# A change to a kernel

A Trainium2 kernel in Tile for eight cores. Each change is traced through the code before it is run; then its result is given, and at the end why.

## The inputs

From the reference program:

~~~python
D_MODEL = 1024
BATCH = 1
SEQ = 1024
DEPTH = 2
N_META = 16
N_MIXERS = 2
N_CONV_LAYERS = (DEPTH + 1) // 2
N_GLA_LAYERS = DEPTH // 2
DN_ALPHA = (2 * DEPTH) ** 0.25
DN_BETA = (8 * DEPTH) ** -0.25
LN_EPS = 1e-5
RMS_EPS = 1e-6
CONV_CH = D_MODEL
CONV_TAPS = 31
CONV_IN = 3 * CONV_CH
GLA_HEADS = 4
GLA_DK = D_MODEL // 2
GLA_DV = D_MODEL
GLA_HK = GLA_DK // GLA_HEADS
GLA_HV = GLA_DV // GLA_HEADS
GLA_GATE_RANK = 16
GLA_TAU = 16.0
GLA_CHUNK = 64
GLA_IN = 2 * GLA_DK + 2 * GLA_DV + GLA_GATE_RANK
DEPTH_2 = 1
D_PLE = 256
D_MIX = D_MODEL
ATTN_HEADS = 8
HEAD_DIM = 64
D_ATTN = ATTN_HEADS * HEAD_DIM
POOL_WINDOWS = (2, 4, 8, 16)
POOL_GROUPS = len(POOL_WINDOWS)
D_POOL = D_MIX - D_ATTN
POOL_CH = D_POOL // POOL_GROUPS
D_IN = 3 * D_ATTN + ATTN_HEADS + D_POOL
D_FF = int(math.ceil(8 * D_MODEL / 3 / 256) * 256)
Q_BLOCK = 128
_drawn_inputs = setup_float32
def setup_float32(seed=0):
    out = dict(first_inputs(seed))
    for name, value in second_inputs(seed + 1).items():
        if name != "x":
            out[name + "_2"] = value
    return out
def setup_float32(seed=0):
    import zlib
    import numpy as np
    out = dict(_drawn_inputs(seed))
    spreads = {}
    factors = {'conv_b_in': 8.0,
     'conv_b_dw': 8.0,
     'conv_norm_g': 8.0,
     'conv_norm_b': 8.0,
     'gla_b_a': 8.0,
     'gla_norm_g': 25.161,
     'g_ple_2': 3.591,
     'conv_b_out': 2.79}
    for name, (base, spread) in spreads.items():
        noise = np.random.default_rng([zlib.crc32(name.encode()), seed]).standard_normal(out[name].shape)
        drawn = base * np.exp(spread * noise) if base else spread * noise
        out[name] = __import__('jax').numpy.asarray(drawn.astype(out[name].dtype))
    for name, factor in factors.items():
        out[name] = (out[name] * factor).astype(out[name].dtype)
    return out
def setup_inputs():
    return {k: jnp.asarray(v).astype(jnp.bfloat16) for k, v in setup_float32(0).items()}
~~~

## The kernel

This version passes the check below. Parts that the changes do not touch are left out, as marked.

~~~python
import contextlib
import numpy as np
import ml_dtypes
import concourse.bass as bass
from concourse import mybir
from concourse.libnrt import PhysicalAddress, get_dma_mask_from_physical, logical_to_physical_core_id
BF = mybir.dt.bfloat16
F32 = mybir.dt.float32
ACTF = mybir.ActivationFunctionType
ALU = mybir.AluOpType
AX = mybir.AxisListType
PSUM = bass.MemoryType.PSUM
ALPHA = 4.0 ** 0.25
SEQ8 = ("core_a", "core_b", "hbm")
GROUPS = [list(range(8))]
NM = 16
T1 = 144
KB = 1024
def input_shard_spec():
    return {
        "p_2": (None, None, SEQ8, None),
        "conv_w_dw": (None, None, SEQ8),
        "conv_b_dw": (None, SEQ8),
    }
# ... lines 25 to 49 left out
def kernel(tc, ins, outs):
    with tc.manual_schedule(engines={mybir.EngineType.PE, mybir.EngineType.Activation, mybir.EngineType.SP,
                                    mybir.EngineType.DVE}):
        _body(tc, ins, outs)
def _body(tc, ins, outs):
    nc = tc.nc
    out = outs[0]
    sp, pe, ve, ac, gp = nc.sync, nc.tensor, nc.vector, nc.scalar, nc.gpsimd
# ... lines 58 to 63 left out
    with tc.tile_pool(name="sb", bufs=1) as pool, tc.tile_pool(name="ps", bufs=1, space=PSUM) as pp:
        class Zone:
            def __init__(s, base, size):
                s.base, s.size, s.cur = base, size, 0
            def reset(s, cur=0):
                s.cur = cur
            def t(s, name, shape, dt):
                n = int(np.prod(shape[1:])) * (4 if dt == F32 else 2)
                n = (n + 31) // 32 * 32
                assert s.cur + n <= s.size, (name, s.cur, n, s.size)
                o = s.base + s.cur
                s.cur += n
                return pool.tile(list(shape), dt, name=name, offset=o)
        base = 0
        def zone(size):
            nonlocal base
            z = Zone(base, size)
            base += size
            return z
        ZP = zone(16 * KB)
# ... lines 84 to 87 left out
        ZG = zone(8 * 2816 * 2)
        ZT = zone(212800 - base)
        psn = [0]
        def ps(shape, dt=F32, tag="mm", bufs=5):
            psn[0] += 1
            return pp.tile(list(shape), dt, name=f"ps{psn[0]}", tag=tag, bufs=bufs)
        def pst(shape, dt=F32):
            return ps(shape, dt, tag="st", bufs=2)
        def mm(o, l, r, start, stop):
            pe.matmul(o, l, r, start=start, stop=stop)
        wz = ZP.t("wz", [128, 512], BF)
        ve.memset(wz[:], 0.0)
        wps = pp.tile([128, 512], F32, name="wps", tag="wps", bufs=1)
        def warm(n):
            for _ in range(n):
                mm(wps[:], wz[:, 0:128], wz[:], True, True)
        SYNC = mybir.DependencyInfo(mybir.DependencyClass.Sync, mybir.DependencyReason.SCHED_ONLY)
        wq = []
        smalls = []
        def wload(dst, src_, look=2):
            i = sp.dma_start(out=dst, in_=src_)
            for d_, s_ in smalls[:3]:
                sp.dma_start(out=d_, in_=s_)
            del smalls[:3]
            if len(wq) >= look:
                tc.add_manual_dep(i.ins, wq[-look].ins.name, SYNC, reason="bounded weight loads in flight")
            wq.append(i)
            return i
        def hold(i, trig):
            tc.add_manual_dep(wq[i].ins, trig.ins.name, SYNC, reason="exchange goes first")
        def wcols(dst, src_, lo, hi, step=256, look=2):
            for a in range(lo, hi, step):
                b = min(a + step, hi)
                wload(dst[:, :, a:b], src_[:, :, a:b], look)
        class Exchange:
            def __init__(s, outs_):
                s.stack = contextlib.ExitStack()
                s.cc = s.stack.enter_context(tc.collective(replica_groups=GROUPS, shared_outs=outs_, sems=len(outs_)))
                s.n = 0
            def send(s, dst, src_, **kw):
                sem = s.cc.sems[s.n]
                s.n += 1
                inc = s.cc.remote_dma_broadcast_einops(dst, src_, remote_sem=sem,
                                                       **(kw or {"rearrange": "R p S f -> S p R f"}))
                s.cc.wait_inc(sem, inc, acquire=[dst])
                return s.cc.last_trigger
            def close(s):
                s.stack.close()
# ... lines 136 to 152 left out
        pnames = [("conv_b_out", 0, 8), ("conv_norm_g", 0, 8), ("conv_norm_b", 0, 8), ("post_ln_g", 0, 8),
                  ("post_ln_g", 1, 8), ("post_ln_b", 0, 8), ("post_ln_b", 1, 8), ("gla_norm_g", 0, 2),
                  ("g_mix_pre_2", 0, 8), ("g_attn_grp_2", 0, 4), ("g_pool_grp_2", 0, 4),
                  ("pool_scale_2", 0, 4), ("g_mix_post_2", 0, 8), ("g_ffn_pre_2", 0, 8), ("g_ffn_post_2", 0, 8)]
        pcol = {}
        prows = []
# ... lines 159 to 171 left out
        def xT(k):
            return xTa[:, k, :] if k < 5 else xTb[:, k - 5, :]
        xo_tok = ZG.t("xo_tok", [128, 1024], BF)
        def wi_load(ti):
            return sp.dma_start(out=wi[:, :, ti, :], in_=wsrc[:, :, ti, bass.ds(pid, 1), :].rearrange("p k s c -> p k (s c)"))
        def x_load(i):
            return ac.dma_start(out=x_tok[:, i, :], in_=ins["x"][0, i * 128:(i + 1) * 128, :])
        ac.dma_start(out=idt[:], in_=d_cbf[:, 0:128])
# ... lines 180 to 183 left out
        ac.dma_start(out=meta[:], in_=ins["meta"][:, :])
# ... lines 185 to 203 left out
        for a in range(0, 8, 2):
            wload(cwo[:, a:a + 2, :], csrc[:, a:a + 2, :], 3)
        glw = ZW1.t("glw", [128, 8, 3088], BF)
        glsrc = ins["gla_w_in"][0].rearrange("(k p) n -> p k n", p=128)
        wcols(glw, glsrc, 2816, 3088, 272, 3)
        wcols(glw, glsrc, 512, 1024, 256, 3)
        iv = len(wq)
        wcols(glw, glsrc, 1024, 2048)
        wmk = ZT.t("wmk", [128, 8, 128], BF)
# ... lines 213 to 222 left out
        for a in range(0, 8, 2):
            wload(gwo[:, a:a + 2, :], gosrc[:, a:a + 2, :])
        w2 = ZW2.t("w2", [128, 8, 2056], BF)
        w2src = ins["w_in_2"][0].rearrange("(k p) n -> p k n", p=128)
        wcols(w2, w2src, 1536, 2056, 264)
        iw2 = len(wq)
        wcols(w2, w2src, 0, 1536)
        def xpose(src_rows, nrow):
            t = ps([128, 8, nrow], BF)
            for k in range(8):
                pe.transpose(t[:, k, :], src_rows[:, k * 128:(k + 1) * 128], ident[0:nrow, 0:nrow])
            return t
# ... lines 235 to 237 left out
        def pc(nm, j, k):
            return pT[:, pcol[(nm, j)] + k:pcol[(nm, j)] + k + 1]
        def pcb(nm, j, k0, nk, T):
            c = pcol[(nm, j)] + k0
            return pTb[:, c:c + nk].unsqueeze(2).broadcast_to([128, nk, T])
        GW = 1068
# ... lines 244 to 254 left out
        CH = ((0, 272, 0, 2), (272, 528, 2, 4), (528, 784, 4, 6), (784, 1040, 6, 8))
        ths = [ZG.t(f"th{i}", [128, 272], BF) for i in range(2)]
        def tx(i):
            ta, tb = ps([128, 5, 128], BF), pst([128, 3, 128], BF)
            for k in range(8):
                pe.transpose(ta[:, k, :] if k < 5 else tb[:, k - 5, :], x_tok[:, i, k * 128:(k + 1) * 128], ident)
            ve.tensor_copy(xTa[:, :, NM + i * 128:NM + (i + 1) * 128], ta[:])
            ac.copy(xTb[:, :, NM + i * 128:NM + (i + 1) * 128], tb[:])
        def proj_in(ci, ti):
            lo, hi = CH[ci][0:2]
            pt = ps([128, 512])
            for k in range(8):
                mm(pt[:, 0:hi - lo], wi[:, k, ti, :], xT(k)[:, lo:hi], k == 0, k == 7)
            return pt
        def conv_weights():
            t2 = pst([128, 64], BF)
            pe.transpose(t2[:], prow2[:], ident[0:64, 0:64])
            ve.tensor_copy(pT2[:], t2[:])
            for s in range(4):
                for g in range(4):
                    gp.tensor_copy(wcol[32 * s:32 * s + 32, g, :], pT2[32 * g:32 * g + 32, 4 + s:36:4])
            gp.tensor_tensor(out=Wd[:], in0=eye32.unsqueeze(1).broadcast_to([128, 32, 32]),
                             in1=wcol[:].rearrange("p g j -> p (g j)").unsqueeze(2).broadcast_to([128, 32, 32]),
                             op=ALU.mult)
        def gate(ci, pga, pa):
            lo, hi = CH[ci][0:2]
            w = hi - lo
            th = ths[ci % 2]
            ac.activation(out=th[:, 0:w], in_=pga[:, 0:w], func=ACTF.Sigmoid, bias=pT2[:, 1:2])
            ve.scalar_tensor_tensor(out=glu[:, 31 + lo:31 + hi], in0=pa[:, 0:w], scalar=pT2[:, 0:1], in1=th[:, 0:w],
                                    op0=ALU.add, op1=ALU.mult)
        def shifts(ci):
            lo, hi = CH[ci][0:2]
            ulo, uhi = (lo + 28 if ci else 0), hi + 28
            for g in range(4):
                for s in range(4):
# ... lines 291 to 293 left out
                    if n_ in (3, 8, 13):
                        ac.copy(o, i_)
                    elif n_ in (1, 5, 10, 14):
                        gp.tensor_copy(o, i_)
                    else:
                        ve.tensor_copy(o, i_)
        def conv(ci):
# ... lines 301 to 303 left out
            for j in range(8):
                for g in range(4):
                    mm(pcv[32 * g:32 * g + 32, 0:w], Wd[:, g * 8 + j, :], gs[:, g, lo + 4 * j:hi + 4 * j], j == 0, j == 7)
            off = NM if ci == 0 else 0
            ve.tensor_scalar(out=sc[:, t0:t1, NM:T1], in0=pcv[:, off:w].rearrange("p (s t) -> p s t", t=128),
                             scalar1=pT2[:, 3:4], scalar2=None, op0=ALU.add)
# ... lines 310 to 312 left out
        def z_proj(ci):
            lo, hi, t0, t1 = CH[ci]
            w = hi - lo
            off = NM if ci == 0 else 0
            pz = ps([128, 512])
            for k in range(8):
                mm(pz[:, 0:w], wi[:, k, 2, :], xT(k)[:, lo:hi], k == 0, k == 7)
            ac.activation(out=sz[:, t0:t1, NM:T1], in_=pz[:, off:w].rearrange("p (s t) -> p s t", t=128),
                          func=ACTF.Silu, bias=pT2[:, 2:3])
            if ci == 0:
                ac.activation(out=sz[:, 0, 0:NM], in_=pz[:, 0:NM], func=ACTF.Silu, bias=pT2[:, 2:3])
                ve.tensor_copy(sz[:, 1:8, 0:NM], sz[:, 0:1, 0:NM].broadcast_to([128, 7, NM]))
        warm(8)
        tx(0)
        warm(3)
        tm = xpose(meta, NM)
        ve.tensor_copy(xTa[:, :, 0:NM], tm[:, 0:5, :])
        ve.tensor_copy(xTb[:, :, 0:NM], tm[:, 5:8, :])
        tx(1)
        conv_weights()
        warm(2)
        ga = [None] * 4
        aa = [None] * 4
# ... lines 336 to 392 left out
        ZG.reset()
        def bc(a, k, T):
            return a.unsqueeze(1).broadcast_to([128, k, T])
        def ln_fin(z, nm, pm, pq, h, T, rev=False):
# ... lines 397 to 402 left out
            ve.tensor_tensor(out=var[:], in0=pq[:], in1=ms[:], op=ALU.subtract)
            ve.tensor_scalar(out=var[:], in0=var[:], scalar1=0.0, scalar2=None, op0=ALU.max)
            xc = z.t(nm + "xc", [128, 8, T], BF)
            ve.tensor_tensor(out=xc[:], in0=h, in1=bc(mub[:], 8, T), op=ALU.subtract)
            ac.activation(out=var[:], in_=var[:], func=ACTF.Ln, bias=epst[:, 0:1])
            ac.activation(out=rs[:], in_=var[:], func=ACTF.Exp, scale=-0.5)
            for s in (slice(4, 8), slice(0, 4)) if rev else (slice(0, 4), slice(4, 8)):
                ve.tensor_tensor(out=xc[:, s, :], in0=xc[:, s, :], in1=bc(rs[:], 4, T), op=ALU.mult)
            return xc
        def affine(dst, xc, ks, g, b):
            for k, e in ks:
                gk, bk = g(k), b(k)
                if e is ac:
                    ac.activation(out=dst[:, k, :], in_=xc[:, k, :], func=ACTF.Identity, scale=gk, bias=bk)
                else:
                    e.tensor_scalar(out=dst[:, k, :], in0=xc[:, k, :], scalar1=gk, scalar2=bk, op0=ALU.mult, op1=ALU.add)
        def rms_rs(z, nm, pq, T, scale, dt=BF):
            r = z.t(nm + "rs32", [128, T], F32)
            rs = z.t(nm + "rs", [128, T], dt)
            ac.activation(out=r[:], in_=pq, func=ACTF.Ln, bias=epst[:, 1:2], scale=scale)
            ac.activation(out=rs[:], in_=r[:], func=ACTF.Exp, scale=-0.5)
            return rs
        pm, pq = pst([128, T1]), pst([128, T1])
        sq0 = ZG.t("sq0", [128, 8, T1], BF)
        ve.tensor_tensor(out=sq0[:, 0:5, :], in0=rc[:, 0:5, :], in1=rc[:, 0:5, :], op=ALU.mult)
        ac.activation(out=sq0[:, 5:8, :], in_=rc[:, 5:8, :], func=ACTF.Square)
        warm(4)
        for k in range(8):
            mm(pm[:], onesN, rc[:, k, :], k == 0, k == 7)
        for k in range(8):
            mm(pq[:], onesN, sq0[:, k, :], k == 0, k == 7)
        warm(12)
        xc = ln_fin(ZG, "ln0", pm, pq, rc[:], T1)
        cg = ZG.t("cg", [128, 8, T1], BF)
# ... lines 437 to 452 left out
        for b in range(3):
            c = (3, 3, 2)[b]
            s = slice(b * 3, b * 3 + c)
            ve.tensor_tensor(out=hp[:, s, :], in0=pgs[b][:, 0:c * T1].rearrange("p (m t) -> p m t", t=T1),
                             in1=xres[:, s, :], op=ALU.add)
# ... lines 458 to 460 left out
            for k in range(b * 3, b * 3 + c):
                mm(pq[:], onesN, sq1[:, k, :], k == 0, k == 7)
        xc = ln_fin(ZG, "ln1", pm, pq, hp[:], T1, True)
        h1_off = ZP.base + ZP.cur
        h1 = ZP.t("h1", [128, 8, T1], BF)
        warm(14)
        affine(h1, xc, ((5, gp), (6, ac), (7, ac), (4, ve), (0, ve), (1, ve), (2, ve), (3, ve)),
               lambda k: pc("post_ln_g", 0, k), lambda k: pc("post_ln_b", 0, k))
# ... lines 469 to 472 left out
        for a in range(0, 8, 2):
            wload(w2o[:, a:a + 2, :], osrc[:, a:a + 2, :])
        ZG.reset()
        ZT.cur = keep_zt
# ... lines 477 to 491 left out
        HKS = 128.0 ** -0.5
        def gproj(dst_psum, col):
            for k in range(8):
                mm(dst_psum, glw[:, k, col:col + 128], h1[:, k, NM:T1], k == 0, k == 7)
# ... lines 496 to 498 left out
        for h in range(4):
            mm(pg[:, h * 128:(h + 1) * 128], wa2[:, h * 128:(h + 1) * 128], a1[:, NM:T1], True, True)
        pgm = pst([128, NM])
        mm(pgm[:], wma2[:], a1[:, 0:NM], True, True)
        for q in range(1, 4):
            gproj(pk_[:, q, :], 512 + q * 128)
# ... lines 505 to 507 left out
        bcs = ZG.t("bcs", [128, 512], F32)
        gh = (slice(0, 256), slice(256, 512))
        for h_ in gh:
            ac.activation(out=gl[:, h_], in_=pg[:, h_], func=ACTF.Abs)
# ... lines 512 to 515 left out
        ac.activation(out=glm[:], in_=pgm[:], func=ACTF.Abs)
        ac.activation(out=glm[:], in_=glm[:], func=ACTF.Exp, scale=-1.0)
        ac.activation(out=glm[:], in_=glm[:], func=ACTF.Ln, bias=1.0)
        for h_ in gh:
            ve.scalar_tensor_tensor(out=gx[:, h_], in0=pg[:, h_], scalar=0.0, in1=gl[:, h_], op0=ALU.min,
                                    op1=ALU.subtract)
        for h_ in gh:
# ... lines 523 to 525 left out
        b8 = bcs[:].rearrange("p (c t) -> p c t", t=64)
        ac.copy(qk[:, 4:8, :], pk_[:])
        q_, k_ = qk[:, 0:4, :], qk[:, 4:8, :]
        C = 16 * 80.0
        S16 = 1.0 / 16
        def expf(nm, src_, scale, shape):
            e = ZG.t(nm, shape, BF)
            ac.activation(out=e[:], in_=src_, func=ACTF.Exp, scale=scale)
            return e
        dd = ZG.t("dd", [128, 4, 128], F32)
        e5 = ZG.t("e5", [128, 4, 128], BF)
        kst = ZG.t("kst", [128, 4, 128], BF)
        for h_ in (slice(0, 2), slice(2, 4)):
            ve.tensor_tensor(out=dd[:, h_, :], in0=b4[:, h_, :], in1=b4[:, h_, 127:128].broadcast_to([128, 2, 128]),
                             op=ALU.subtract)
            ac.activation(out=e5[:, h_, :], in_=dd[:, h_, :], func=ACTF.Exp, scale=-S16)
        for h_ in (slice(0, 2), slice(2, 4)):
            ve.tensor_tensor(out=kst[:, h_, :], in0=k_[:, h_, :], in1=e5[:, h_, :], op=ALU.mult)
        dg = ZG.t("dg", [128, 8, 64], F32)
        gp.tensor_tensor(out=dg[:], in0=b8, in1=b8[:, :, 31:32].broadcast_to([128, 8, 64]), op=ALU.subtract)
        dfin = ZG.t("dfin", [128, 4], F32)
        ac.activation(out=dfin[:].unsqueeze(2), in_=b4[:, :, 127:128], func=ACTF.Exp, scale=S16)
        gxm = ZG.t("gxm", [128, NM], F32)
        ve.scalar_tensor_tensor(out=gxm[:], in0=pgm[:], scalar=0.0, in1=glm[:], op0=ALU.min, op1=ALU.subtract)
        bm = ZG.t("bm", [128, NM], F32)
        ve.tensor_tensor_scan(out=bm[:], data0=rmask[:, 1:1 + NM], data1=gxm[:], initial=0.0, op0=ALU.mult, op1=ALU.add)
        dm = ZG.t("dm", [128, NM], F32)
        ve.tensor_scalar(out=dm[:], in0=bm[:], scalar1=bm[:, NM - 1:NM], scalar2=None, op0=ALU.subtract)
        ac.activation(out=dm[:], in_=dm[:], func=ACTF.Exp, scale=-S16)
# ... lines 555 to 562 left out
        for k in range(8):
            mm(pvh[0][:], h1[:, k, NM:T1], glw[:, k, 1024:1536], k == 0, k == 7)
        ac.copy(v[:, 0:512], pvh[0][:])
        for cp in (gp.tensor_copy(wmk[:], glw[:, :, bass.ds(ghid * 128 + 512, 128)]),
                   gp.tensor_copy(wmv[:], glw[:, :, bass.ds(gpid * 128 + 1024, 128)])):
            tc.add_manual_dep(cp.ins, z_sent.ins.name, SYNC, reason="the exchange goes first")
        pkt = ps([128, 4, 128], BF)
        kstT = ZG.t("kstT", [128, 4, 128], BF)
        def v_mm(lo, hi):
            for k in range(lo, hi):
                mm(pvh[1][:], h1[:, k, NM:T1], glw[:, k, 1536:2048], k == 0, k == 7)
        def kst_T(a):
            for h in (a, a + 1):
                pe.transpose(pkt[:, h, :], kst[:, h, :], ident)
            ve.tensor_copy(kstT[:, a:a + 2, :], pkt[:, a:a + 2, :])
# ... lines 578 to 581 left out
        v_mm(6, 8)
        ac.copy(v[:, 512:1024], pvh[1][:])
        ve.tensor_copy(sS2[:, :, :, 128], db)
        ve.tensor_tensor(out=sS2[:, :, :, 129], in0=db, in1=sS2[:, :, :, 128], op=ALU.subtract)
        pmk = pst([128, 256])
        for hh in range(2):
            p_ = ps([128, 512])
            for h in (2 * hh, 2 * hh + 1):
                mm(p_[:, (h % 2) * 256:(h % 2) * 256 + 256], kstT[:, h, :], v[:, h * 256:(h + 1) * 256], True, True)
            (ac.copy if hh else ve.tensor_copy)(sS[:, hh * 4:hh * 4 + 4, 0:128], p_[:].rearrange("p (s e) -> p s e", e=128))
            if hh == 0:
                for k in range(8):
# ... lines 594 to 598 left out
        ve.tensor_tensor(out=kmm[:], in0=pmk[:, 0:NM], in1=dm[:], op=ALU.mult)
        vm = ZG.t("vm", [NM, 128], BF)
        ve.tensor_copy(vm[:], pmk[0:NM, 128:256])
        ve.tensor_scalar(out=dg[:], in0=dg[:], scalar1=C, scalar2=-C, op0=ALU.min, op1=ALU.max)
        e3 = expf("e3", dg[:], -S16, [128, 8, 64])
        df = ZG.t("df", [128, 4, 128], F32)
# ... lines 605 to 619 left out
        ve.tensor_tensor(out=kd[:], in0=k8, in1=e3[:], op=ALU.mult)
        gproj(pq_[:, 1, :], 128)
        psm = pst([128, 128])
        mm(psm[:], kmT[:], vm[:], True, True)
        gproj(pq_[:, 2, :], 256)
        gproj(pq_[:, 3, :], 384)
        ac.activation(out=qk[:, 0:4, :], in_=pq_[:], func=ACTF.Copy, scale=HKS)
# ... lines 627 to 632 left out
        def later(i):
            tc.add_manual_dep(i.ins, qin_i.ins.name, SYNC, reason="not before the GLA queries")
        P = ZT.t("P", [128, 8, 128], F32)
# ... lines 636 to 638 left out
        ve.tensor_tensor(out=dcol[:], in0=rS[:, :, 128], in1=rS[:, :, 129], op=ALU.add)
# ... lines 640 to 642 left out
        for r in range(0, 8, 2):
            ac.copy(sP[:, r:r + 2, :], P[:, r:r + 2, :])
        p_sent = ex.send(rP[:], sP[:])
        hold(iw2 + 2, p_sent)
        ac.preload_act_table_set("silu_and_others")
        qin_i = gp.tensor_tensor(out=qin[:], in0=q_, in1=e1[:], op=ALU.mult)
        tc.add_manual_dep(qin_i.ins, p_sent.ins.name, SYNC, reason="the exchange goes first")
# ... lines 650 to 652 left out
        for hh in range(2):
            p_ = ps([128, 4, 128])
            for q in range(4):
                gproj(p_[:, q, :], 2048 + (hh * 4 + q) * 128)
            ac.activation(out=rg[:, hh * 4:hh * 4 + 4, :], in_=p_[:], func=ACTF.Silu)
        for h in range(4):
            mm(pat[0:64, h, 0:64], kd[:, 2 * h, :], qd[:, 2 * h, :], True, True)
            mm(pat[64:128, h, 64:128], kd[:, 2 * h + 1, :], qd[:, 2 * h + 1, :], True, True)
            mm(pat[0:64, h, 64:128], ko[:, h, :], qo[:, h, :], True, True)
        ac.preload_act_table_set("natural_log_exp_and_others")
        ZW1.reset()
        wu = ZW1.t("wu", [128, 8, 2816], BF)
        usrc = ins["w_ffn_up_2"][0].rearrange("(k p) n -> p k n", p=128)
        iwu = len(wq)
        wcols(wu, usrc, 0, 2816)
        ve.tensor_tensor(out=At[0:64, :, :], in0=pat[0:64, :, :],
                         in1=tri01[0:64].unsqueeze(1).broadcast_to([64, 4, 128]), op=ALU.mult)
        ve.tensor_tensor(out=At[64:128, :, 64:128], in0=pat[64:128, :, 64:128],
                         in1=tri01[64:128, 64:128].unsqueeze(1).broadcast_to([64, 4, 64]), op=ALU.mult)
# ... lines 672 to 679 left out
        pos = [ps([128, 4, 128]) for _ in range(2)]
        warm(2)
        for hv in range(8):
            mm(pos[hv // 4][:, hv % 4, :], rP[:, hv, :], qin[:, hv // 2, :], hv % 4 == 0, False)
        for hh in range(2):
# ... lines 685 to 689 left out
            ve.tensor_tensor(out=og[:, hh * 4:hh * 4 + 4, :], in0=po[:], in1=rg[:, hh * 4:hh * 4 + 4, :], op=ALU.mult)
        warm(3)
        orr = ZG.t("orr", [128, 512], F32)
        ors = ZG.t("ors", [128, 4, 128], BF)
        og2 = og[:].rearrange("p (h two) t -> p h two t", two=2)
        for hh in range(2):
            for h in (2 * hh, 2 * hh + 1):
                for e in range(2):
                    mm(prs[:, h * 128:(h + 1) * 128], ones1, osq[:, 2 * h + e, :], e == 0, e == 1)
            cs_ = slice(hh * 256, hh * 256 + 256)
            ac.activation(out=orr[:, cs_], in_=prs[:, cs_], func=ACTF.Ln, bias=epst[:, 1:2], scale=1.0 / 256)
            ac.activation(out=ors[:, 2 * hh:2 * hh + 2, :].rearrange("p h t -> p (h t)"), in_=orr[:, cs_], func=ACTF.Exp,
                          scale=-0.5)
            ve.tensor_tensor(out=og2[:, 2 * hh:2 * hh + 2, :, :], in0=og2[:, 2 * hh:2 * hh + 2, :, :],
                             in1=ors[:, 2 * hh:2 * hh + 2, :].unsqueeze(2).broadcast_to([128, 2, 2, 128]), op=ALU.mult)
        warm(3)
        hp = ZG.t("hp2", [128, 8, 128], BF)
        sq2 = ZG.t("sq2", [128, 8, 128], BF)
        pieces = ((0, 4), (4, 6), (6, 8))
        pgo = [ps([128, hi - lo, 128]) for lo, hi in pieces]
        pm, pq = pst([128, 128]), pst([128, 128])
        def proj4(p_, w_sb, rhs, nk, m0, k0=0, first=True, last=True, col0=0):
            for q in range(4):
                for k in range(nk):
                    cc = col0 + (m0 + q) * 128
                    mm(p_[:, q, :], w_sb[:, k0 + k, cc:cc + 128], rhs[:, k0 + k, :], first and k == 0 and q == 0,
                       last and k == nk - 1 and q == 3)
        for kh in range(2):
            for i, (lo, hi) in enumerate(pieces):
                for m in range(lo, hi):
                    for k in range(kh * 4, kh * 4 + 4):
                        mm(pgo[i][:, m - lo, :], gwo[:, k, m * 128:(m + 1) * 128], og[:, k, :], k == 0 and m == lo,
                           k == 7 and m == hi - 1)
        for i, (lo, hi) in enumerate(pieces):
            s = slice(lo, hi)
            ve.tensor_tensor(out=hp[:, s, :], in0=pgo[i][:], in1=hres[:, s, :], op=ALU.add)
            ac.activation(out=sq2[:, s, :], in_=hp[:, s, :], func=ACTF.Square)
# ... lines 727 to 730 left out
        ZW4.reset()
        wpg = ZW4.t("wpg", [128, 8, 1024], BF)
        ZT.reset()
        warm(12)
        xc = ln_fin(ZT, "ln2", pm, pq, hp[:], 128)
        h2 = ZP.t("h2", [128, 8, 128], BF)
# ... lines 737 to 745 left out
        ac.activation(out=sqh[:, 0:4, :], in_=h2[:, 0:4, :], func=ACTF.Square)
        h2g = pool.tile([128, 8, 128], BF, name="h2g", offset=h1_off)
# ... lines 748 to 751 left out
        sQK = ZG.t("sQK", [64, 8, 2, 128], BF)
        rQK = ZG.t("rQK", [128, 8, 2, 128], BF)
        sV = ZG.t("sV", [128, 8, 64], BF)
        rV = ZG.t("rV", [128, 8, 64], BF)
# ... lines 756 to 765 left out
        rfl = ZT.t("rfl", [128, 8, 2], BF)
        ex = Exchange([rfl[:], rQK[0:64], rV[:], uh[96:128], rat[:]])
        gp.memset(rQK[64:67, :, 0, :], 1.0)
        later(gp.memset(vA[:, :, 64:128], 1.0))
        pqk = [ps([128, 4, 128]), ps([128, 4, 128])]
        for gi in range(2):
            proj4(pqk[gi], w2, hg2, 4, 0, 0, True, False, col0=gi * 512)
        pss = pst([128, 256])
        for k in range(8):
# ... lines 775 to 778 left out
        for k in range(8):
            mm(pfl[:], hg2[:, k, :], w2[:, k, 1536:1544], k == 0, k == 7)
        proj4(pqk[0], w2, hg2, 4, 0, 4, False, True)
        proj4(pqk[1], w2, hg2, 4, 0, 4, False, True, col0=512)
        rsx = ZT.t("rsx", [128, 129], F32)
        rsb = ZT.t("rsb", [128, 129], F32)
        ac.activation(out=rsx[:], in_=pss[:, 0:129], func=ACTF.Ln, bias=epst[:, 1:2], scale=1.0 / 1024)
        ac.activation(out=rsb[:], in_=rsx[:], func=ACTF.Exp, scale=-0.5)
# ... lines 787 to 790 left out
        ve.scalar_tensor_tensor(out=fx[:], in0=pfl[:], scalar=rtok, in1=bfg[:], op0=ALU.mult, op1=ALU.add)
        ac.activation(out=fa[:], in_=fx[:], func=ACTF.Abs)
        ac.activation(out=fa[:], in_=fa[:], func=ACTF.Exp, scale=-1.0)
        ac.activation(out=fa[:], in_=fa[:], func=ACTF.Ln, bias=1.0)
        def qk_out(gi, par):
            pr = slice(par * 64, par * 64 + 64)
            ve.scalar_tensor_tensor(out=sQK[:, par::2, gi, :], in0=pqk[gi][pr, :, :], scalar=(0.125, 1.0)[gi],
                                    in1=rsb[pr, 0:128].unsqueeze(1).broadcast_to([64, 4, 128]),
                                    op0=ALU.mult, op1=ALU.mult)
        qk_out(0, 0)
        ve.scalar_tensor_tensor(out=fx[:], in0=fx[:], scalar=0.0, in1=fa[:], op0=ALU.min, op1=ALU.subtract)
        ve.tensor_copy(sf[:, :, 0], fx[:])
        ve.tensor_tensor(out=sf[:, :, 1], in0=fx[:], in1=sf[:, :, 0], op=ALU.subtract)
# ... lines 804 to 806 left out
        qk_out(1, 1)
        qk_sent = ex.send(rQK[0:64].rearrange("p r a t -> p r (a t)"), sQK[:].rearrange("p r a t -> p r (a t)"))
        pv_ = ps([128, 512])
        for k in range(8):
            mm(pv_[:], hg2[:, k, :], w2[:, k, 1024:1536], k == 0, k == 7)
        ac.activation(out=sV[:].rearrange("p h d -> p (h d)"), in_=pv_[:], func=ACTF.Copy, scale=rtok)
        hold(iwu + 3, ex.send(rV[:], sV[:]))
        fl = ZT.t("fl", [128, 8], F32)
        fp_ = ZT.t("fp_", [128, 8], F32)
        cs4 = ZT.t("cs4", [128, 8, 4], BF)
        one8 = ZT.t("one8", [128, 8], F32)
        gp.memset(one8[:], 1.0)
        gp.memset(cs4[:, :, 3:4], 1.0)
        ve.tensor_tensor(out=fl[:], in0=rfl[:, :, 0], in1=rfl[:, :, 1], op=ALU.add)
        ve.tensor_tensor_scan(out=fp_[:], data0=one8[:], data1=fl[:], initial=0.0, op0=ALU.mult, op1=ALU.add)
        ve.tensor_tensor(out=fp_[:], in0=fp_[:], in1=fl[:], op=ALU.subtract)
        pcs = pst([128, 8])
        mm(pcs[:], cf[:, 0:128], fl[:], True, False)
        mm(pcs[:], cf[:, 128:256], fp_[:], False, True)
        uT = ZT.t("uT", [128, 512], BF)
        pu_ = ps([128, 512])
        for k in range(4):
            mm(pu_[:], hg2[:, k, :], w2[:, k, 1544:2056], k == 0, k == 7)
        c32 = ZT.t("c32", [128, 8], F32)
        ve.tensor_scalar(out=c32[:], in0=pcs[:], scalar1=-1.0, scalar2=None, op0=ALU.mult)
        for i in range(3):
            ve.tensor_copy(cs4[:, :, i], c32[:])
            if i < 2:
                ve.tensor_tensor(out=c32[:], in0=c32[:], in1=cs4[:, :, i], op=ALU.subtract)
        for k in range(4, 6):
            mm(pu_[:], hg2[:, k, :], w2[:, k, 1544:2056], k == 0, k == 7)
        pcr = ps([128, 1024], BF)
        for r in range(8):
            pe.transpose(pcr[0:4, r * 128:(r + 1) * 128], cs4[:, r, :], ident)
        for k in range(6, 8):
            mm(pu_[:], hg2[:, k, :], w2[:, k, 1544:2056], k == 0, k == 7)
        warm(1)
        ve.tensor_copy(rQK[64:68, 0:4, 1, :], pcr[0:4, 0:512].rearrange("p (r t) -> p r t", t=128))
        ac.copy(rQK[64:68, 4:8, 1, :], pcr[0:4, 512:1024].rearrange("p (r t) -> p r t", t=128))
        ac.activation(out=uT[:], in_=pu_[:], func=ACTF.Copy, scale=rtok)
        uh_sent = ex.send(uh[96:128], uT[96:128, :], repeat="R p f -> S p R f")
        uhs = ZT.t("uhs", [128, 512], BF)
        ucp = gp.tensor_copy(uhs[96:128, :], uh[96:128, bass.ds((gpid + 7) & 7, 1), :].rearrange("p r f -> p (r f)"))
        ZW2.reset()
        wg = ZW2.t("wg", [128, 8, 2816], BF)
        gsrc = ins["w_ffn_gate_2"][0].rearrange("(k p) n -> p k n", p=128)
        iwg = len(wq)
        wcols(wg, gsrc, 0, 2816)
        hold(iwg, uh_sent)
        pgsrc = ins["w_ple_gate_2"][0].rearrange("(k p) n -> p k n", p=128)
        for a in range(0, 8, 2):
            wload(wpg[:, a:a + 2, :], pgsrc[:, a:a + 2, :], 4)
        negm = ZT.t("negm", [128, 8], F32)
        negh = ZT.t("negh", [128, 8, 2], F32)
        negb = ZT.t("negb", [128, 8, 4], BF)
        gp.memset(negb[:], 1.0)
        PT = [ZG.t(f"PT{j}", [128, 1024 - 128 * j], BF) for j in range(8)]
        at = ZG.t("at", [64, 8, 128], BF)
        rec = ZG.t("rec", [64, 1024], F32)
        p1 = {}
        def pass1(i):
            nk = (i + 1) * 128
            p1[i] = []
            for lo in range(0, nk, 512):
                hi = min(lo + 512, nk)
                p_ = ps([128, 512])
                last = hi == nk
                mm(p_[:, 0:hi - lo], rQK[0:67, i, 0, :], rQK[0:67, lo // 128:hi // 128, 1, :], True, not last)
                if last:
                    mm(p_[:, hi - lo - 128:hi - lo], ident, mS, False, True)
                p1[i].append((p_, hi - lo))
        def rowmax(i):
            parts = p1[i]
            if len(parts) == 1:
                ve.tensor_reduce(out=negm[:, i:i + 1], in_=parts[0][0][:, 0:parts[0][1]], op=ALU.max, axis=AX.X,
                                 negate=True)
            else:
                for a, (p_, w) in enumerate(parts):
                    ve.tensor_reduce(out=negh[:, i, a:a + 1], in_=p_[:, 0:w], op=ALU.max, axis=AX.X, negate=True)
                ve.tensor_tensor(out=negm[:, i:i + 1], in0=negh[:, i, 0:1], in1=negh[:, i, 1:2], op=ALU.min)
        def maxrow(half):
            hb_ = slice(4 * half, 4 * half + 4)
            ve.tensor_copy(negb[:, hb_, 3], negm[:, hb_])
            pnr = pst([4, 512], BF)
            for i in range(4):
                pe.transpose(pnr[:, i * 128:(i + 1) * 128], negb[:, 4 * half + i, :], ident)
            ac.copy(rQK[64:68, hb_, 0, :], pnr[:].rearrange("p (r t) -> p r t", t=128))
        pos2 = [None] * 3
        QS = ((0, 512), (512, 768), (768, 1024))
        def score(half, j):
            q1 = (half + 1) * 512
            q0 = max(half * 512, j * 128)
            w = q1 - q0
            p_ = ps([128, 512])
            dg_ = j >= 4 * half
            mm(p_[:, 0:w], rQK[0:68, j, 1, :], rQK[0:68, q0 // 128:q1 // 128, 0, :], True, not dg_)
            if dg_:
                mm(p_[:, 0:128], ident, mST, False, True)
            ac.activation(out=PT[j][:, q0 - j * 128:q1 - j * 128], in_=p_[:, 0:w], func=ACTF.Exp)
        def pv(half, j):
            for i, (a, b) in enumerate(((0, 512),) if half == 0 else ((512, 768), (768, 1024))):
                if j * 128 >= b:
                    continue
                if j == 0:
                    pos2[half + i] = pst([128, 512]) if half == 0 else ps([128, 256])
                q0 = max(a, j * 128)
                mm(pos2[half + i][:, q0 - a:b - a], vA[:, j, :], PT[j][:, q0 - j * 128:b - j * 128], j == 0,
                   j == b // 128 - 1)
        def den(i, step):
            a, b = QS[i]
            if step == 0:
                ac.activation(out=rec[:, a:b], in_=pos2[i][64:128, :], func=ACTF.Ln)
            else:
                ac.activation(out=rec[:, a:b], in_=rec[:, a:b], func=ACTF.Exp, scale=-1.0)
        def norm(i):
            a, b = QS[i]
            ve.tensor_tensor(out=at[:, a // 128:b // 128, :], in0=pos2[i][0:64, :].rearrange("p (s t) -> p s t", t=128),
                             in1=rec[:, a:b].rearrange("p (s t) -> p s t", t=128), op=ALU.mult)
        mix = ZG.t("mix", [128, 8, 128], BF)
        mxg = ZG.t("mxg", [128, 8, 128], BF)
        ZA = Zone(ZG.base, 4096)
        msq = ZA.t("msq", [128, 8, 128], BF)
        pqs = [None, None]
        def mix_stats(part):
            s = slice(part * 4, part * 4 + 4)
            ve.tensor_tensor(out=msq[:, s, :], in0=mix[:, s, :], in1=mix[:, s, :], op=ALU.mult)
            pqs[part] = pst([128, 128])
            for k in range(4):
                mm(pqs[part][:], ones1, msq[:, part * 4 + k, :], k == 0, k == 3)
            return rms_rs(ZA, f"mx{part}", pqs[part][:], 128, 1.0 / 512)
        vcp = gp.tensor_copy(vA[:, :, 0:64], rV[:])
        for k in range(4):
            cp = gp.tensor_scalar(out=w2o[:, k, :], in0=w2o[:, k, :], scalar1=pc("g_attn_grp_2", 0, k), scalar2=None,
                                  op0=ALU.mult)
            for first in (vcp, ucp):
                tc.add_manual_dep(cp.ins, first.ins.name, SYNC, reason="attention inputs go first")
        for i in range(4):
            pass1(i)
            rowmax(i)
        pass1(4)
        warm(1)
        maxrow(0)
        warm(1)
        rowmax(4)
        pass1(5)
        rowmax(5)
        score(0, 0)
        score(0, 1)
        pass1(6)
        rowmax(6)
        score(0, 2)
        score(0, 3)
        pass1(7)
        yb = ZT.t("yb", [128, 4, 128], BF)
        py = ps([128, 4, 128])
        for g in range(4):
            gs_ = slice(g * 128, g * 128 + 128)
            mm(py[:, g, :], uT[:, gs_], bpm[:, gs_], True, False)
            mm(py[:, g, :], uhs[96:128, gs_], bph[96:128, gs_], False, True)
        ac.copy(yb[:], py[:])
        rowmax(7)
        for j in range(4):
            pv(0, j)
        ppl = ps([128, 4, 128])
        for g in range(4):
            mm(ppl[:, g, :], wpl[:, g, :], yb[:, g, :], True, True)
        warm(2)
        den(0, 0)
        den(0, 1)
        maxrow(1)
        ve.tensor_tensor(out=mix[:, 4:8, :], in0=ppl[:], in1=pcb("pool_scale_2", 0, 0, 4, 128), op=ALU.mult)
        warm(2)
        rsp = mix_stats(1)
        norm(0)
        ve.tensor_tensor(out=mxg[:, 4:8, :], in0=mix[:, 4:8, :], in1=pcb("g_pool_grp_2", 0, 0, 4, 128), op=ALU.mult)
        ve.tensor_tensor(out=mxg[:, 4:8, :], in0=mxg[:, 4:8, :], in1=bc(rsp[:], 4, 128), op=ALU.mult)
        for j in range(8):
            score(1, j)
            if j >= 2:
                pv(1, j - 2)
        den(1, 0)
        pv(1, 6)
        pv(1, 7)
        den(2, 0)
        den(1, 1)
        den(2, 1)
        norm(1)
        norm(2)
        hold(iwg + 4, ex.send(rat[:], at[:]))
        ex.close()
        pmp = [ps([128, 4, 128]) for _ in range(2)]
        for mh in range(2):
            proj4(pmp[mh], w2o, mxg, 4, mh * 4, 4, True, True)
        mp = PT[0][:].rearrange("p (k t) -> p k t", t=128)
        for mh in range(2):
            ac.copy(mp[:, mh * 4:mh * 4 + 4, :], pmp[mh][:])
        warm(5)
        ve.tensor_copy(mix[0:64, 0:4, :], rat[:, 0::2, :])
        ve.tensor_copy(mix[64:128, 0:4, :], rat[:, 1::2, :])
        pma = [ps([128, hi - lo, 128]) for lo, hi in pieces]
        def attn_out(a, b):
            for m in range(a, b):
                i = 0 if m < 4 else m // 2 - 1
                lo, hi = pieces[i]
                for k in range(4):
                    mm(pma[i][:, m - lo, :], w2o[:, k, m * 128:(m + 1) * 128], mix[:, k, :], k == 0 and m == lo,
                       k == 3 and m == hi - 1)
        attn_out(0, 2)
        rsa = mix_stats(0)
        attn_out(2, 8)
        for i, (lo, hi) in enumerate(pieces):
            s = slice(lo, hi)
            ve.tensor_tensor(out=mxg[:, s, :], in0=pma[i][:], in1=bc(rsa[:], hi - lo, 128), op=ALU.mult)
            ve.tensor_tensor(out=mxg[:, s, :], in0=mxg[:, s, :], in1=mp[:, s, :], op=ALU.add)
        ZT.reset()
        h3 = pool.tile([128, 8, 128], BF, name="h3", offset=wd_off)
        yg = pool.tile([128, 8, 128], BF, name="yg", offset=xres_off)
        hg3 = ZT.t("hg3", [128, 8, 128], BF)
        sq3 = ZT.t("sq3", [128, 8, 128], BF)
        y = ZT.t("moy", [128, 8, 128], BF)
        pq = pst([128, 128])
        halves = (slice(0, 4), slice(4, 8))
        for lo, hi in pieces:
            s = slice(lo, hi)
            ac.activation(out=sq3[:, s, :], in_=mxg[:, s, :], func=ACTF.Square)
            for k in range(lo, hi):
                mm(pq[:], ones1, sq3[:, k, :], k == 0, k == 7)
        for mh, s in enumerate(halves):
            ve.tensor_tensor(out=yg[:, s, :], in0=mxg[:, s, :], in1=ggf[:, mh * 4:mh * 4 + 4].unsqueeze(2)
                             .broadcast_to([128, 4, 128]), op=ALU.mult)
        rs = rms_rs(ZT, "mo", pq[:], 128, 1.0 / 1024)
        for s in halves:
            ve.tensor_tensor(out=yg[:, s, :], in0=yg[:, s, :], in1=bc(rs[:], 4, 128), op=ALU.mult)
            ve.tensor_tensor(out=hg3[:, s, :], in0=yg[:, s, :], in1=h2g[:, s, :], op=ALU.add)
        for mh, s in enumerate(halves):
            ve.tensor_tensor(out=y[:, s, :], in0=mxg[:, s, :], in1=pcb("g_mix_post_2", 0, mh * 4, 4, 128), op=ALU.mult)
        for s in halves:
            ve.tensor_tensor(out=y[:, s, :], in0=y[:, s, :], in1=bc(rs[:], 4, 128), op=ALU.mult)
            ve.tensor_tensor(out=h3[:, s, :], in0=y[:, s, :], in1=h2[:, s, :], op=ALU.add)
            ac.activation(out=sq3[:, s, :], in_=h3[:, s, :], func=ACTF.Square)
# ... lines 1047 to 1052 left out
        wpp = ZW3.t("wpp", [128, 2, 1024], BF)
        wload(wpp[:], ins["w_ple_proj_2"][0].rearrange("(k p) n -> p k n", p=128), 4)
        gpl = ZW3.t("gpl", [128, 1024], BF)
        wload(gpl[:], ins["g_ple_2"][0:1, :].broadcast_to([128, 1024]), 4)
        for a in range(0, 1024, 256):
            for k in (0, 11):
                wload(wd[:, k:k + 11, a:a + 256], dsrc[:, k:k + 11, a:a + 256], 3)
        warm(7)
        ff = ZT.t("ff", [128, 22, 128], BF)
        gt = [ZT.t(f"gt{i}", [128, 4, 128], BF) for i in range(2)]
        rs3 = None
        for bi, m in enumerate(range(0, 22, 4)):
            c = min(4, 22 - m)
            pg_, pu_ = ps([128, 4, 128]), ps([128, 4, 128])
            for pt, wsb in ((pg_, wg), (pu_, wu)):
                if bi == 0:
                    proj4(pt, wsb, hg3, 4, 0, 0, True, False)
                    proj4(pt, wsb, hg3, 4, 0, 4, False, True)
                    continue
                for q in range(c):
# ... lines 1073 to 1089 left out
        NCH = 4
        CW = 1024 // NCH
# ... lines 1092 to 1094 left out
        for a_ in tgs:
            ve.memset(a_[:, 0:1], 0.0)
            ac.copy(a_[:, 1:2], epst[:, 0:1])
        ve.memset(e3[:, 0:1], 0.0)
        ac.copy(e3[:, 1:2], epst[:, 0:1])
        def down(i):
            lo, hi = pieces[i]
            for m in range(lo, hi):
                for k in range(22):
                    mm(pfo[i][:, m - lo, :], wd[:, k, m * 128:(m + 1) * 128], ff[:, k, :], k == 0 and m == lo,
                       k == 21 and m == hi - 1)
# ... lines 1106 to 1114 left out
        for hf in range(2):
            p_ = ps([128, 512])
            for k in range(2):
                mm(p_[:], pTk[:, k, :], wpp[:, k, hf * 512:(hf + 1) * 512], k == 0, k == 1)
            ac.activation(out=scr[:], in_=p_[:], func=ACTF.Square, accum_out=ss[:, hf:hf + 1])
            ve.tensor_copy(eh[:, hf * 512:(hf + 1) * 512], p_[:])
        es = ZW3.t("es", [128, 1], F32)
        ve.tensor_tensor(out=es[:], in0=ss[:, 0:1], in1=ss[:, 1:2], op=ALU.add)
        ac.activation(out=es[:], in_=es[:], func=ACTF.Ln, bias=epst[:, 1:2], scale=1.0 / 1024)
        ac.activation(out=es[:], in_=es[:], func=ACTF.Exp, scale=-0.5)
# ... lines 1125 to 1128 left out
        def down_sq(i):
            lo, hi = pieces[i]
            ac.activation(out=sq4[:, lo:hi, :], in_=pfo[i][:], func=ACTF.Square)
            ve.tensor_tensor(out=y4[:, lo:hi, :], in0=pfo[i][:], in1=pcb("g_ffn_post_2", 0, lo, hi - lo, 128), op=ALU.mult)
        def ple(p_, src_, s, lo, hi):
            for k in range(lo, hi):
                mm(p_[:], src_[:, k, :], wpg[:, k, s], k == 0, k == 7)
        down_sq(0)
        down(1)
        down_sq(1)
        down(2)
        down_sq(2)
        s0 = slice(0, CW)
        p3, py0 = ps([128, CW]), ps([128, CW])
        pq = pst([128, 129])
        def stat(lo, hi):
            for k in range(lo, hi):
                mm(pq[:, 0:128], ones1, sq4[:, k, :], k == 0, False)
            for k in range(lo, hi):
                mm(pq[:, 128:129], sq4[:, k, :], ones1[:, 0:1], False, k == 7)
# ... lines 1149 to 1156 left out
        ac.activation(out=r32[:], in_=pq[:], func=ACTF.Ln, bias=epst[:, 1:2], scale=1.0 / 1024)
        ac.activation(out=rs4[:], in_=r32[:, 0:128], func=ACTF.Exp, scale=-0.5)
        ac.activation(out=rs4t[:], in_=r32[:, 128:129], func=ACTF.Exp, scale=-0.5)
        ve.tensor_copy(e3[:], p3[:])
        for s in halves:
            ve.tensor_tensor(out=h4[:, s, :], in0=y4[:, s, :], in1=bc(rs4[:], 4, 128), op=ALU.mult)
            ve.tensor_tensor(out=h4[:, s, :], in0=h4[:, s, :], in1=h3[:, s, :], op=ALU.add)
            if s.start == 0:
# ... lines 1165 to 1169 left out
        for lo, hi in ((0, 4), (4, 8)):
            for k in range(lo, hi):
                pe.transpose(th4[k // 4][:, k % 4 * 128:(k % 4 + 1) * 128], h4[:, k, :], ident)
            ple(pgs4[1], h4, slice(CW, 2 * CW), lo, hi)
        for c in range(NCH):
            s = slice(c * CW, (c + 1) * CW)
            pg_ = pgs4[c]
            if c > 1:
# ... lines 1178 to 1183 left out
        with tc.collective(replica_groups=GROUPS, shared_outs=[a[:, 1:8, :] for a in allfs], sems=NCH) as cc:
            for arm in tc.SwitchCoreId([mybir.EngineType.Pool, mybir.EngineType.SP], n=128):
# ... lines 1186 to 1190 left out
                for c in range(NCH):
                    if rank:
                        cc.remote_dma(allfs[c][:, rank, :], allfs[c][:, 0, :], remote_sem=cc.sems[c], pid=to.pnc,
                                      routing_id=to.rid,
                                      dma_engine_mask=get_dma_mask_from_physical(arm.pa.phys, to.phys))
                    else:
                        inc = 0
                        for r in range(1, 8):
# ... lines 1199 to 1203 left out
~~~

## The check

Each version is built for the chip and then run in the instruction-level simulator with its race detector on. The run must end, and the outputs must be finite and agree with the reference within bounds. A version can fail by a data race, a semaphore race, a deadlock, NaN or inf, wrong values, a read of memory that it has not written, or a refusal by the build. The simulator fills memory that was never written with NaN and refuses most reads of bytes that still belong to an earlier tile. Tile gives a tile its slot at its first write; tiles of one tag take their slots in the order in which the code first writes them, while other ready work may be reordered; a deadlock over slots is found when the kernel is built. The race detector takes semaphore waits and drains, with what follows from them, as order. Queue order serves between TensorE's matmuls and transposes, except in the row-tile case below; on another engine it does not order a compute instruction's write after an earlier compute instruction's read, whatever the distance. It also counts as data races, when nothing orders them, two engines on one PSUM bank and 32-partition quadrant, reads included; two matmuls from different row tiles of one tiling mode into one bank and quadrant; and two Pool instructions in which different Q7 cores both read or both write the same 16 partitions, the cores being counted from each operand's start partition. A wait on an engine's compute instruction covers its earlier compute instructions. Most reads of SBUF or PSUM bytes last written under another tensor's name are refused, padding included.

## Change 1, to the kernel above

~~~diff
--- before.py
+++ after.py
@@ -875,22 +875,33 @@
                 if last:
                     mm(p_[:, hi - lo - 128:hi - lo], ident, mS, False, True)
                 p1[i].append((p_, hi - lo))
+        def half_max(i, a):
+            p_, w = p1[i][a]
+            dst = negm[:, i:i + 1] if len(p1[i]) == 1 else negh[:, i, a:a + 1]
+            ve.tensor_reduce(out=dst, in_=p_[:, 0:w], op=ALU.max, axis=AX.X, negate=True)
         def rowmax(i):
-            parts = p1[i]
-            if len(parts) == 1:
-                ve.tensor_reduce(out=negm[:, i:i + 1], in_=parts[0][0][:, 0:parts[0][1]], op=ALU.max, axis=AX.X,
-                                 negate=True)
-            else:
-                for a, (p_, w) in enumerate(parts):
-                    ve.tensor_reduce(out=negh[:, i, a:a + 1], in_=p_[:, 0:w], op=ALU.max, axis=AX.X, negate=True)
-                ve.tensor_tensor(out=negm[:, i:i + 1], in0=negh[:, i, 0:1], in1=negh[:, i, 1:2], op=ALU.min)
-        def maxrow(half):
+            for a in range(len(p1[i])):
+                half_max(i, a)
+            if len(p1[i]) == 2:
+                join_max(i)
+        def join_max(i):
+            ve.tensor_tensor(out=negm[:, i:i + 1], in0=negh[:, i, 0:1], in1=negh[:, i, 1:2], op=ALU.min)
+        def row_copy(i, parts):
+            for a in parts:
+                p_, w = p1[i][a]
+                ac.copy(wpg[:, i - 4, a * 512:a * 512 + w], p_[:, 0:w])
+        def copied_max(i, n, dst):
+            ve.tensor_scalar(out=wpg[:, i - 4, 0:n], in0=wpg[:, i - 4, 0:n], scalar1=-1.0, scalar2=3e38, op0=ALU.mult,
+                             op1=ALU.min, accum_out=dst)
+        def max_cols(half):
             hb_ = slice(4 * half, 4 * half + 4)
             ve.tensor_copy(negb[:, hb_, 3], negm[:, hb_])
+        def maxrow(half, eng):
+            hb_ = slice(4 * half, 4 * half + 4)
             pnr = pst([4, 512], BF)
             for i in range(4):
                 pe.transpose(pnr[:, i * 128:(i + 1) * 128], negb[:, 4 * half + i, :], ident)
-            ac.copy(rQK[64:68, hb_, 0, :], pnr[:].rearrange("p (r t) -> p r t", t=128))
+            eng(rQK[64:68, hb_, 0, :], pnr[:].rearrange("p (r t) -> p r t", t=128))
         pos2 = [None] * 3
         QS = ((0, 512), (512, 768), (768, 1024))
         def score(half, j):
@@ -943,47 +954,52 @@
         for i in range(4):
             pass1(i)
             rowmax(i)
+        max_cols(0)
         pass1(4)
-        warm(1)
-        maxrow(0)
-        warm(1)
         rowmax(4)
         pass1(5)
-        rowmax(5)
-        score(0, 0)
-        score(0, 1)
+        row_copy(5, (0, 1))
+        maxrow(0, ac.copy)
+        copied_max(5, 768, negm[:, 5:6])
         pass1(6)
-        rowmax(6)
-        score(0, 2)
-        score(0, 3)
+        row_copy(6, (0, 1))
         pass1(7)
+        row_copy(7, (0,))
+        half_max(7, 1)
+        copied_max(6, 896, negm[:, 6:7])
+        copied_max(7, 512, negh[:, 7, 0:1])
+        join_max(7)
+        max_cols(1)
+        for j in range(4):
+            score(0, j)
         yb = ZT.t("yb", [128, 4, 128], BF)
         py = ps([128, 4, 128])
         for g in range(4):
             gs_ = slice(g * 128, g * 128 + 128)
             mm(py[:, g, :], uT[:, gs_], bpm[:, gs_], True, False)
             mm(py[:, g, :], uhs[96:128, gs_], bph[96:128, gs_], False, True)
-        ac.copy(yb[:], py[:])
-        rowmax(7)
+        maxrow(1, ve.tensor_copy)
+        ve.tensor_copy(yb[:], py[:])
+        score(1, 0)
+        score(1, 1)
         for j in range(4):
             pv(0, j)
         ppl = ps([128, 4, 128])
         for g in range(4):
             mm(ppl[:, g, :], wpl[:, g, :], yb[:, g, :], True, True)
-        warm(2)
+        ve.tensor_tensor(out=mix[:, 4:8, :], in0=ppl[:], in1=pcb("pool_scale_2", 0, 0, 4, 128), op=ALU.mult)
+        for j in range(2, 6):
+            score(1, j)
+            pv(1, j - 2)
+        rsp = mix_stats(1)
+        ve.tensor_tensor(out=mxg[:, 4:8, :], in0=mix[:, 4:8, :], in1=pcb("g_pool_grp_2", 0, 0, 4, 128), op=ALU.mult)
+        ve.tensor_tensor(out=mxg[:, 4:8, :], in0=mxg[:, 4:8, :], in1=bc(rsp[:], 4, 128), op=ALU.mult)
+        for j in range(6, 8):
+            score(1, j)
+            pv(1, j - 2)
         den(0, 0)
         den(0, 1)
-        maxrow(1)
-        ve.tensor_tensor(out=mix[:, 4:8, :], in0=ppl[:], in1=pcb("pool_scale_2", 0, 0, 4, 128), op=ALU.mult)
-        warm(2)
-        rsp = mix_stats(1)
         norm(0)
-        ve.tensor_tensor(out=mxg[:, 4:8, :], in0=mix[:, 4:8, :], in1=pcb("g_pool_grp_2", 0, 0, 4, 128), op=ALU.mult)
-        ve.tensor_tensor(out=mxg[:, 4:8, :], in0=mxg[:, 4:8, :], in1=bc(rsp[:], 4, 128), op=ALU.mult)
-        for j in range(8):
-            score(1, j)
-            if j >= 2:
-                pv(1, j - 2)
         den(1, 0)
         pv(1, 6)
         pv(1, 7)
~~~

### Trace

**Step 1. The diff, hunk by hunk.**
- Helpers: `rowmax` is split into `half_max` and `join_max`. They use `p1` tiles (tag "mm", 5 slots), `negm` and `negh`.
- New `row_copy(i, parts)`: ACT copies PSUM score tiles into `wpg[:, i - 4, ...]`, bf16.
- New `copied_max(i, n, dst)`: DVE `tensor_scalar` in place on `wpg`, with `accum_out` into `negm` or `negh`.
- `maxrow` is split. `max_cols` writes `negb`; `maxrow(half, eng)` transposes into a "st" tile (2 slots) and copies to `rQK[64:68]`.
- Schedule: `rowmax(5)`, `rowmax(6)` and part of `rowmax(7)` become copies. All of `maxrow(1)` moves before `pv(0, j)`. The `score(1, j)` calls move up, `den(0, *)` and `norm(0)` move down, the pool chain moves, and four `warm` calls go.

**Step 2. Do the copies have the right shapes?** `pass1(5)` makes widths 512 and 256, so `row_copy(5, (0, 1))` fills `wpg[:, 1, 0:768]`, and `copied_max(5, 768, ...)` reads just that. `pass1(6)` makes 512 and 384, so n is 896, in row 2. `pass1(7)` makes 512 and 512; part 0 goes to `wpg[:, 3, 0:512]`, and `half_max(7, 1)` writes `negh[:, 7, 1:2]`. `copied_max(7, 512, negh[:, 7, 0:1])` supplies the other half before `join_max(7)`. The row length is 1024, so every index is in bounds. Shapes close.

**Step 3. Is the reduction the right one?** Multiplication by -1 leaves -s. Accumulated with `op1` as a minimum, this gives -max(s), what the old `negate=True` reduction gave. `negm` and `negh` are F32. The maximum is taken over bf16-rounded scores, but it is subtracted as a common shift that numerator and denominator share. ACT may read PSUM and write SBUF bf16; DVE in place on SBUF is legal. The Trainium skill does not say which operator the accumulator output uses, so this rests on the builder's convention.

**Step 4. PSUM slots.** On "mm", `pass1(4)` takes two tiles, freed by `rowmax(4)`. `pass1(5)` takes two, freed by ACT's copies. `pass1(6)` and `pass1(7)` take two each, freed by ACT copies and `half_max(7, 1)`. Later `py` is freed by the `yb` copy, `ppl` by the multiply into `mix`, and `pos2[1]`, `pos2[2]` live until `norm`, leaving three slots for scores. On "st": `pnr` of half 0, `pnr` of half 1, `pos2[0]` and `pqs[1]` come in that order; `pos2[0]` waits for the first `pnr`, `pqs[1]` for the second. Nothing here needs a slot from an instruction behind it, provided the copies into `wpg` can run.

**Step 5. Who else writes `wpg`?** The tile is made with `wpg = ZW4.t("wpg", [128, 8, 1024], BF)` and is the PLE gate weight. Before the attention code, unchanged, stand:
`wcols(wg, gsrc, 0, 2816)`, `hold(iwg, uh_sent)`, then
`for a in range(0, 8, 2): wload(wpg[:, a:a + 2, :], pgsrc[:, a:a + 2, :], 4)`.
The weight load of rows 0 to 7 therefore comes earlier in the program than `row_copy`. Tile must order the ACT write after the DMA write of the same bytes: `row_copy(5)` waits for the load a=0 (rows 0 and 1), and `row_copy(6)` and `row_copy(7)` wait for a=2 (rows 2 and 3). No race follows, but two questions do: when can those loads finish, and what do the weights hold afterwards?

**Step 6. When can the `wpg` loads finish?** `wcols(wg, ..., 0, 2816)` with step 256 issues 11 loads, numbers iwg to iwg+10. The `wpg` loads are iwg+11 to iwg+14. Near the end of attention stands `hold(iwg + 4, ex.send(rat[:], at[:]))`, whose body is `tc.add_manual_dep(wq[i].ins, trig.ins.name, SYNC, ...)`. The argument order is that of `wload`, where the new load waits for `wq[-look]`. So load iwg+4 waits for the trigger of the attention send.

The bounded chain, by hand: `wg` loads use look 2, so iwg+6 waits for iwg+4 and iwg+8 for iwg+6. The `wpg` loads use look 4: a=0 (iwg+11) waits for iwg+7, and a=2 (iwg+12) waits for iwg+8. The manual edges put a=2 behind iwg+4 and hence behind the send. For a=0 the manual edges run iwg+7, iwg+5, iwg+3, iwg+1, which avoid iwg+4. But SP is in the `manual_schedule` engine set, so its loads issue in code order, iwg+4 before iwg+11. The DMA page of the Trainium skill says a semaphore wait happens on the issuing sequencer before dispatch, so SP stops at iwg+4 and a=0 is held too.

**Step 7. Does the send depend on the copies?** `ex.send(rat[:], at[:])` reads `at`, written by `norm(0)`, `norm(1)` and `norm(2)`. `norm(1)` needs `pos2[1]`, from `pv(1, j)`, from `PT[j]`, from `score(1, j)`. That reads `rQK[64:68]`, which `maxrow(1, ve.tensor_copy)` writes from `negb`, which `max_cols(1)` writes from `negm[:, 4:8]`. `negm[:, 6:7]` comes from `copied_max(6, 896, ...)`, which reads what `row_copy(6, (0, 1))` writes. That copy waits for load a=2, which waits through iwg+8 and iwg+6 for iwg+4, which waits for the send. The circle is closed by data edges and manual edges alone. In-order ACT and SP close a second one already at `row_copy(5)`.

Before the change nothing in attention touched `wpg`, so a hold on its load behind the attention send was harmless.

**Step 8. Remaining places.** Were the circle absent, `ple` would read `wpg[:, k, s]` with rows 1 to 3 overwritten by negated scores, giving wrong weights; no printed line reloads them. That comes later than the stall. The move of the `yb` copy to DVE is legal, as is the PSUM read in `maxrow(1, ve.tensor_copy)`. The `vA` rows and `uhs` are written by Pool before their reads.

**Step 9. Weighing.** The waiting circle is certain on every schedule: send, load iwg+4, load a=2, `row_copy(6)`, scores of half 1, send. It stands before any output, so the spoilt gate weights would not be reached. The forecast is a deadlock, met by the build's ordering or by a simulator that stops.

Verdict before the run: it deadlocks (chance of passing: 3 in 100).

### Result

The version deadlocked.

~~~text
concourse.bass_interp.DeadlockException: Deadlock detected!
Tile allf0_2441 (needed by I-2706, InstMemset from kernel.py::1183) is waiting for a slot of tag 'offset=18432 bytes=4096 bufs=1 align_bytes=32' of pool 'sb' (bufs=1); live tiles on the bytes of that tag's free slots: wu_1263.
Tile allf1_2442 (needed by I-2707, InstMemset from kernel.py::1183) is waiting for a slot of tag 'offset=22528 bytes=4096 bufs=1 align_bytes=32' of pool 'sb' (bufs=1); live tiles on the bytes of that tag's free slots: wu_1263.
Tile allf2_2443 (needed by I-2708, InstMemset from kernel.py::1183) is waiting for a slot of tag 'offset=26624 bytes=4096 bufs=1 align_bytes=32' of pool 'sb' (bufs=1); live tiles on the bytes of that tag's free slots: wu_1263.
Tile allf3_2444 (needed by I-2709, InstMemset from kernel.py::1183) is waiting for a slot of tag 'offset=30720 bytes=4096 bufs=1 align_bytes=32' of pool 'sb' (bufs=1); live tiles on the bytes of that tag's free slots: wu_1263.
Tile ps88_1758 (needed by I-1759, InstMatmult from kernel.py::97) is waiting for a slot of tag 'mm' of pool 'ps' (bufs=5); all of that tag's slots are held by ps82_1735, ps83_1737, ps85_1749, ps86_1751, ps87_1756.
If the tiles on a line above must be live at the same time, raise bufs= for their tag or give some of them another tag.
If tiles on the same bytes must be live at the same time, give one of them other bytes, for example with offset= or a larger ring window.
Core 0, ins I-1677, InstDMACopy from kernel.py::108 deadlocked waiting for instruction I-1876, InstRemoteDMABroadcastHostgenTriggerAnt from kernel.py::130 to complete in instruction I-1677
Core 0, ins I-1678, InstDMACopy from kernel.py::108 deadlocked waiting for instruction I-1677, InstDMACopy from kernel.py::108 to start in instruction I-1678
Core 0, ins I-1679, InstDMACopy from kernel.py::108 deadlocked waiting for instruction I-1677, InstDMACopy from kernel.py::108 to complete in instruction I-1679
[cut]
~~~

## Trying a fix

Steps 6 and 7 found it: I-1677, held for trigger I-1876, is weight load iwg+4; ps82 to ps87 are unfreed pass-one scores, so ps88 waits. The repair must issue the `wpg` loads after the last `copied_max`, which also cures step 8's spoilt gate weights.

~~~diff
--- before.py
+++ after.py
@@ -854,7 +854,4 @@
         wcols(wg, gsrc, 0, 2816)
         hold(iwg, uh_sent)
-        pgsrc = ins["w_ple_gate_2"][0].rearrange("(k p) n -> p k n", p=128)
-        for a in range(0, 8, 2):
-            wload(wpg[:, a:a + 2, :], pgsrc[:, a:a + 2, :], 4)
         negm = ZT.t("negm", [128, 8], F32)
         negh = ZT.t("negh", [128, 8, 2], F32)
@@ -971,4 +968,7 @@
         join_max(7)
         max_cols(1)
+        pgsrc = ins["w_ple_gate_2"][0].rearrange("(k p) n -> p k n", p=128)
+        for a in range(0, 8, 2):
+            wload(wpg[:, a:a + 2, :], pgsrc[:, a:a + 2, :], 4)
         for j in range(4):
             score(0, j)
~~~

The copies now write `wpg` first, waiting only for earlier users of its bytes, and the loads wait for the copies. The four loads keep places iwg+11 to iwg+14, so every look-back and hold stays as it was, and the gate weights land last. The risks left are the accumulator's operator in `copied_max` and a slot fault in the new score order. The printed slot orders show none, so passing is likely. Chance of passing: 83 in 100.

The patched version passed the check.

The pass confirms that issuing the `wpg` loads behind `join_max(7)` and `max_cols(1)` removes the deadlock and that the outputs stay within bounds; it was not run on a chip. It cures the fault. The change stays whole; the loads give up only their independence of the scratch use. Correction: "ps82 to ps87" is too wide, since the message omits ps84. The message does not name load iwg+4, but the printed lines point to it: I-1876 comes after I-1759, a pass-one matmul, and the only printed hold of a weight load for a send that stands after pass one is `hold(iwg + 4, ex.send(rat[:], at[:]))`.

## Why change 1 failed

The deciding rule: a write follows an earlier write of the same bytes in code order, and a manual Sync dependency like `hold`'s is a wait, even on a later instruction. So a buffer whose load waits behind a hold cannot be scratch, after that load in code order, for the work that releases the hold; scratch use that stands before the load is free of the circle, as in the patched version. The rule comes from the code and Tile's dependency tracking. Before the change nothing in attention touched `wpg`, so its loads could wait safely.

On a chip. The build stops while the instructions are being ordered, so no program exists and nothing reaches a chip.

The trace in hindsight. The forecast was right, by the right cause. Steps 5 to 7 decided it, and their load numbers hold on recount.

Step 3 left the accumulator's operator to a builder convention; the patched version keeps those lines and passes, which shows that it serves within the check's bounds in the simulator. Step 4's condition, that the copies can run, failed, and the "mm" slots ran out as it implied. Step 8's second fault, spoilt gate weights, is absent from the patched version, which loads `wpg` after the scratch use.

To carry over. When a change borrows a weight buffer as scratch, find the buffer's load in code order and every `hold` on that queue, and, where the load stands before the scratch use, check whether the trigger that a held load waits for depends on the scratch result.
